# Attention stages software-pipelined across head pairs on PE, ACT and DVE, with PE warm-up matmuls in the attention and split-norm stages

A Trainium2 kernel in raw Bass, reviewed for correctness before it was run.

## The reference

~~~python
import math
import jax, jax.numpy as jnp
from jax import lax
import numpy as np
D_MODEL = 1024
BATCH = 1
SEQ = 1024
DEPTH = 1
MIX_WIDTH = D_MODEL
HG_HEADS = 4
HG_DK = 128
HG_DV = 128
HG_KEY_WIDTH = HG_HEADS * HG_DK
HG_VAL_WIDTH = HG_HEADS * HG_DV
HG_CHUNK = 64
ATT_HEADS = 8
ATT_KV_HEADS = 2
ATT_GROUP = ATT_HEADS // ATT_KV_HEADS
ATT_HD = 64
ATT_Q_WIDTH = ATT_HEADS * ATT_HD
ATT_KV_WIDTH = ATT_KV_HEADS * ATT_HD
WINDOW = 128
ATT_BLOCK = 128
HG_COLS = 2 * HG_KEY_WIDTH + 2 * HG_VAL_WIDTH
ATT_COLS = ATT_Q_WIDTH + 2 * ATT_KV_WIDTH
IN_COLS = HG_COLS + ATT_COLS
D_FF = 2816
CONV_W = 3
EPS = 1e-6
def rmsnorm(x, w, eps=EPS):
    xf = x.astype(jnp.float32)
    inv = lax.rsqrt(jnp.mean(xf * xf, axis=-1, keepdims=True) + eps)
    return (xf * inv * w.astype(jnp.float32)).astype(x.dtype)
def hgrn2_chunkwise(q, k, v, log_f):
    B, S, H, DK = q.shape
    DV = v.shape[-1]
    n = S // HG_CHUNK
    def to_chunks(a):
        return a.astype(jnp.float32).reshape(B, n, HG_CHUNK, H, a.shape[-1]).transpose(1, 0, 3, 2, 4)
    qc, kc, vc, gc = to_chunks(q), to_chunks(k), to_chunks(v), to_chunks(log_f)
    causal = jnp.tril(jnp.ones((HG_CHUNK, HG_CHUNK), dtype=bool))[:, :, None]
    def step(state, inp):
        qi, ki, vi, gi = inp
        b = jnp.cumsum(gi, axis=2)
        rel = b[:, :, :, None, :] - b[:, :, None, :, :]
        decay = jnp.exp(jnp.where(causal, rel, -jnp.inf))
        scores = jnp.einsum('bhtk,bhsk,bhtsk->bhts', qi, ki, decay)
        intra = jnp.einsum('bhts,bhsv->bhtv', scores, vi)
        inter = jnp.einsum('bhtk,bhkv->bhtv', qi * jnp.exp(b), state)
        b_last = b[:, :, -1:, :]
        new_state = state * jnp.exp(b_last)[:, :, 0, :, None] + jnp.einsum(
            'bhsk,bhsv->bhkv', ki * jnp.exp(b_last - b), vi)
        return new_state, intra + inter
    state0 = jnp.zeros((B, H, DK, DV), jnp.float32)
    _, out = lax.scan(step, state0, (qc, kc, vc, gc))
    return out.transpose(1, 0, 3, 2, 4).reshape(B, S, H, DV)
def sliding_window_attention_with_sinks(q, k, v, sinks):
    B, S = q.shape[0], q.shape[1]
    nb = S // ATT_BLOCK
    scale = 1.0 / math.sqrt(ATT_HD)
    qb = q.astype(jnp.float32).reshape(B, nb, ATT_BLOCK, ATT_KV_HEADS, ATT_GROUP, ATT_HD)
    def band_keys(a):
        ap = jnp.pad(a.astype(jnp.float32), ((0, 0), (ATT_BLOCK, 0), (0, 0), (0, 0)))
        ap = ap.reshape(B, nb + 1, ATT_BLOCK, ATT_KV_HEADS, ATT_HD)
        return jnp.concatenate([ap[:, :-1], ap[:, 1:]], axis=2)
    kb, vb = band_keys(k), band_keys(v)
    scores = jnp.einsum('bnqhgd,bnkhd->bnhgqk', qb, kb) * scale
    qi = jnp.arange(ATT_BLOCK)[:, None]
    kj = jnp.arange(2 * ATT_BLOCK)[None, :]
    dist = qi + ATT_BLOCK - kj
    band = (dist >= 0) & (dist < WINDOW)
    key_pos = jnp.arange(nb)[:, None] * ATT_BLOCK + jnp.arange(2 * ATT_BLOCK)[None, :] - ATT_BLOCK
    mask = band[None] & (key_pos >= 0)[:, None, :]
    scores = jnp.where(mask[None, :, None, None], scores, -jnp.inf)
    sink = sinks.astype(jnp.float32).reshape(ATT_KV_HEADS, ATT_GROUP)[None, None, :, :, None, None]
    m = jnp.maximum(jnp.max(scores, axis=-1, keepdims=True), sink)
    p = jnp.exp(scores - m)
    denom = jnp.sum(p, axis=-1, keepdims=True) + jnp.exp(sink - m)
    out = jnp.einsum('bnhgqk,bnkhd->bnqhgd', p / denom, vb)
    return out.reshape(B, S, ATT_HEADS * ATT_HD)
def causal_depthwise_conv(a, w, b):
    C = a.shape[-1]
    y = lax.conv_general_dilated(
        a, w[:, None, :].astype(a.dtype), window_strides=(1,), padding=[(CONV_W - 1, 0)],
        dimension_numbers=('NWC', 'WIO', 'NWC'), feature_group_count=C)
    return y + b.astype(a.dtype)
def first_inputs(seed: int = 0) -> dict:
    key = jax.random.key(seed)
    ks = jax.random.split(key, 16)
    f32 = jnp.float32
    nrm = lambda k, shape, s: jax.random.normal(k, shape, f32) * s
    return {
        "x": jax.random.normal(ks[0], (BATCH, SEQ, D_MODEL), f32),
        "norm_mix_w": 1.0 + nrm(ks[1], (DEPTH, D_MODEL), 0.02),
        "w_in": nrm(ks[2], (DEPTH, D_MODEL, IN_COLS), D_MODEL ** -0.5),
        "b_attn": nrm(ks[3], (DEPTH, ATT_COLS), 0.02),
        "lb_logits": nrm(ks[4], (DEPTH + 1, HG_KEY_WIDTH), 0.1),
        "hg_norm_w": 1.0 + nrm(ks[5], (DEPTH, HG_DV), 0.02),
        "sinks": nrm(ks[6], (DEPTH, ATT_HEADS), 0.5),
        "w_out": nrm(ks[7], (DEPTH, MIX_WIDTH, D_MODEL), MIX_WIDTH ** -0.5),
        "norm_ffn_w": 1.0 + nrm(ks[8], (DEPTH, D_MODEL), 0.02),
        "w_gate": nrm(ks[9], (DEPTH, D_MODEL, D_FF), D_MODEL ** -0.5),
        "w_up": nrm(ks[10], (DEPTH, D_MODEL, D_FF), D_MODEL ** -0.5),
        "conv_w": nrm(ks[11], (DEPTH, CONV_W, D_FF), CONV_W ** -0.5),
        "conv_b": nrm(ks[12], (DEPTH, D_FF), 0.02),
        "w_down": nrm(ks[13], (DEPTH, D_FF, D_MODEL), D_FF ** -0.5),
        "final_norm_w": 1.0 + nrm(ks[14], (D_MODEL,), 0.02),
    }
def first_block(x, norm_mix_w, w_in, b_attn, lb_logits, hg_norm_w, sinks, w_out,
              norm_ffn_w, w_gate, w_up, conv_w, conv_b, w_down, final_norm_w):
    B, S, _ = x.shape
    lb_all = jnp.cumsum(jax.nn.softmax(lb_logits.astype(jnp.float32), axis=0), axis=0)[:DEPTH]
    h = x
    for l in range(DEPTH):
        u = rmsnorm(h, norm_mix_w[l])
        proj = u @ w_in[l]
        hq, hf, hi, hg, att = jnp.split(
            proj, [HG_KEY_WIDTH, 2 * HG_KEY_WIDTH, 2 * HG_KEY_WIDTH + HG_VAL_WIDTH, HG_COLS], axis=-1)
        lb = lb_all[l]
        f = lb + (1.0 - lb) * jax.nn.sigmoid(hf.astype(jnp.float32))
        log_f = jnp.log(f).reshape(B, S, HG_HEADS, HG_DK)
        k_hg = (1.0 - f).reshape(B, S, HG_HEADS, HG_DK)
        q_hg = hq.astype(jnp.float32).reshape(B, S, HG_HEADS, HG_DK) * (HG_DK ** -0.5)
        v_hg = hi.reshape(B, S, HG_HEADS, HG_DV)
        o_hg = hgrn2_chunkwise(q_hg, k_hg, v_hg, log_f)
        o_hg = rmsnorm(o_hg, hg_norm_w[l]).reshape(B, S, HG_VAL_WIDTH)
        o_hg = (o_hg * jax.nn.silu(hg.astype(jnp.float32))).astype(h.dtype)
        att = att + b_attn[l]
        aq, ak, av = jnp.split(att, [ATT_Q_WIDTH, ATT_Q_WIDTH + ATT_KV_WIDTH], axis=-1)
        o_att = sliding_window_attention_with_sinks(
            aq.reshape(B, S, ATT_HEADS, ATT_HD),
            ak.reshape(B, S, ATT_KV_HEADS, ATT_HD),
            av.reshape(B, S, ATT_KV_HEADS, ATT_HD),
            sinks[l]).astype(h.dtype)
        mix = jnp.concatenate([o_hg, o_att], axis=-1)
        h = h + mix @ w_out[l]
        v = rmsnorm(h, norm_ffn_w[l])
        gate = causal_depthwise_conv(v @ w_gate[l], conv_w[l], conv_b[l])
        h = h + (jax.nn.silu(gate) * (v @ w_up[l])) @ w_down[l]
    return rmsnorm(h, final_norm_w)
POOL_WINDOWS = (2, 4, 8, 16)
N_POOL_GROUPS = len(POOL_WINDOWS)
POOL_GROUP_DIM = D_MODEL // 8
POOL_W = N_POOL_GROUPS * POOL_GROUP_DIM
FOX_HEADS = 8
FOX_HEAD_DIM = 64
FOX_W = FOX_HEADS * FOX_HEAD_DIM
Q_BLOCK = 128
OFF_POOL = 0
OFF_Q = OFF_POOL + POOL_W
OFF_K = OFF_Q + FOX_W
OFF_V = OFF_K + FOX_W
OFF_F = OFF_V + FOX_W
OFF_GP = OFF_F + FOX_HEADS
OFF_GF = OFF_GP + D_MODEL
IN_W = OFF_GF + D_MODEL
N_MEM = 256
X_HEADS = 4
X_HEAD_DIM = 128
X_W = X_HEADS * X_HEAD_DIM
CONV_WIDTH = 3
RMS_EPS = 1e-6
def rms_norm(x, g):
    xf = x.astype(jnp.float32)
    y = xf * lax.rsqrt(jnp.mean(xf * xf, axis=-1, keepdims=True) + RMS_EPS)
    return (y * g.astype(jnp.float32)).astype(x.dtype)
def shift_right(z, n):
    return jnp.pad(z, ((0, 0), (n, 0), (0, 0)))[:, : z.shape[1]]
def pool_mixer(u, pool_w, pool_scale):
    B, S, _ = u.shape
    uf = u.astype(jnp.float32)
    cs = jnp.cumsum(uf, axis=1)
    t = jnp.arange(S)
    outs = []
    for g, w in enumerate(POOL_WINDOWS):
        sl = slice(g * POOL_GROUP_DIM, (g + 1) * POOL_GROUP_DIM)
        csg = cs[..., sl]
        cnt = jnp.minimum(t + 1, w).astype(jnp.float32)[None, :, None]
        outs.append((csg - shift_right(csg, w)) / cnt - uf[..., sl])
    pooled = jnp.stack(outs, axis=2).astype(u.dtype)
    mixed = jnp.einsum("bsgc,gcd->bsgd", pooled, pool_w).reshape(B, S, POOL_W)
    return mixed * pool_scale
def fox_attention(q, k, v, log_f):
    B, S, H, Dh = q.shape
    nb = S // Q_BLOCK
    scale = 1.0 / math.sqrt(Dh)
    cT = jnp.cumsum(log_f.astype(jnp.float32), axis=1).transpose(0, 2, 1)
    qb = q.reshape(B, nb, Q_BLOCK, H, Dh).transpose(1, 0, 2, 3, 4)
    cb = cT.reshape(B, H, nb, Q_BLOCK).transpose(2, 0, 1, 3)
    kpos = jnp.arange(S)
    def one_block(args):
        qi, ci, bi = args
        s = jnp.einsum("bqhd,bkhd->bhqk", qi, k, preferred_element_type=jnp.float32) * scale
        s = s + ci[..., :, None] - cT[:, :, None, :]
        qpos = bi * Q_BLOCK + jnp.arange(Q_BLOCK)
        s = jnp.where(kpos[None, :] <= qpos[:, None], s, -jnp.inf)
        p = jax.nn.softmax(s, axis=-1)
        return jnp.einsum("bhqk,bkhd->bqhd", p.astype(v.dtype), v)
    out = lax.map(one_block, (qb, cb, jnp.arange(nb)))
    return out.transpose(1, 0, 2, 3, 4).reshape(B, S, H * Dh)
def mem_attention(h, mem_n, w_xq, w_xkv, w_xo):
    B, S, _ = h.shape
    M = mem_n.shape[1]
    q = (h @ w_xq).reshape(B, S, X_HEADS, X_HEAD_DIM)
    kv = mem_n @ w_xkv
    k = kv[..., :X_W].reshape(B, M, X_HEADS, X_HEAD_DIM)
    v = kv[..., X_W:].reshape(B, M, X_HEADS, X_HEAD_DIM)
    s = jnp.einsum("bqhd,bmhd->bhqm", q, k, preferred_element_type=jnp.float32) / math.sqrt(X_HEAD_DIM)
    p = jax.nn.softmax(s, axis=-1)
    o = jnp.einsum("bhqm,bmhd->bqhd", p.astype(v.dtype), v).reshape(B, S, X_W)
    return o @ w_xo
def conv_ffn(h, w_up, conv_w, conv_b, w_down):
    z = h @ w_up
    zc = conv_w[2] * z + conv_w[1] * shift_right(z, 1) + conv_w[0] * shift_right(z, 2) + conv_b
    g, u = zc[..., :D_FF], zc[..., D_FF:]
    return (jax.nn.gelu(g, approximate=True) * u) @ w_down
def second_inputs(seed: int = 0) -> dict:
    key = jax.random.key(seed)
    ks = jax.random.split(key, 32)
    L, D = DEPTH, D_MODEL
    f32 = jnp.float32
    def nrm(k, shape, fan_in):
        return jax.random.normal(k, shape, f32) * (fan_in ** -0.5)
    def gain(k):
        return 1.0 + 0.05 * jax.random.normal(k, (L, D), f32)
    b_forget = (jnp.linspace(1.0, 5.0, FOX_HEADS, dtype=f32)[None, :]
                + 0.1 * jax.random.normal(ks[5], (L, FOX_HEADS), f32))
    return {
        "x": jax.random.normal(ks[0], (BATCH, SEQ, D), f32),
        "mem": jax.random.normal(ks[1], (BATCH, N_MEM, D), f32),
        "mix_pre_g": gain(ks[2]),
        "mix_post_g": gain(ks[3]),
        "w_in": nrm(ks[4], (L, D, IN_W), D),
        "b_forget": b_forget,
        "pool_w": nrm(ks[6], (L, N_POOL_GROUPS, POOL_GROUP_DIM, POOL_GROUP_DIM), POOL_GROUP_DIM),
        "pool_scale": 1.0 + 0.1 * jax.random.normal(ks[7], (L, POOL_W), f32),
        "w_pool_br": nrm(ks[8], (L, POOL_W, D), POOL_W),
        "w_fox_br": nrm(ks[9], (L, FOX_W, D), FOX_W),
        "w_mix_out": nrm(ks[10], (L, D, D), D),
        "xa_pre_g": gain(ks[11]),
        "xa_post_g": gain(ks[12]),
        "mem_g": gain(ks[13]),
        "w_xq": nrm(ks[14], (L, D, X_W), D),
        "w_xkv": nrm(ks[15], (L, D, 2 * X_W), D),
        "w_xo": nrm(ks[16], (L, X_W, D), X_W),
        "ffn_pre_g": gain(ks[17]),
        "ffn_post_g": gain(ks[18]),
        "w_up": nrm(ks[19], (L, D, 2 * D_FF), D),
        "conv_w": nrm(ks[20], (L, CONV_WIDTH, 2 * D_FF), CONV_WIDTH),
        "conv_b": 0.01 * jax.random.normal(ks[21], (L, 2 * D_FF), f32),
        "w_down": nrm(ks[22], (L, D_FF, D), D_FF),
    }
def second_block(x, mem, mix_pre_g, mix_post_g, w_in, b_forget, pool_w, pool_scale,
              w_pool_br, w_fox_br, w_mix_out, xa_pre_g, xa_post_g, mem_g, w_xq, w_xkv,
              w_xo, ffn_pre_g, ffn_post_g, w_up, conv_w, conv_b, w_down):
    B, S, _ = x.shape
    for l in range(DEPTH):
        h = rms_norm(x, mix_pre_g[l])
        z = h @ w_in[l]
        u_pool = z[..., OFF_POOL:OFF_Q]
        q = z[..., OFF_Q:OFF_K].reshape(B, S, FOX_HEADS, FOX_HEAD_DIM)
        k = z[..., OFF_K:OFF_V].reshape(B, S, FOX_HEADS, FOX_HEAD_DIM)
        v = z[..., OFF_V:OFF_F].reshape(B, S, FOX_HEADS, FOX_HEAD_DIM)
        log_f = jax.nn.log_sigmoid((z[..., OFF_F:OFF_GP] + b_forget[l]).astype(jnp.float32))
        gate_pool = jax.nn.sigmoid(z[..., OFF_GP:OFF_GF])
        gate_fox = jax.nn.sigmoid(z[..., OFF_GF:])
        y_pool = pool_mixer(u_pool, pool_w[l], pool_scale[l]) @ w_pool_br[l]
        y_fox = fox_attention(q, k, v, log_f) @ w_fox_br[l]
        merged = gate_pool * y_pool + gate_fox * y_fox
        x = x + rms_norm(merged @ w_mix_out[l], mix_post_g[l])
        h = rms_norm(x, xa_pre_g[l])
        mem_n = rms_norm(mem, mem_g[l])
        x = x + rms_norm(mem_attention(h, mem_n, w_xq[l], w_xkv[l], w_xo[l]), xa_post_g[l])
        h = rms_norm(x, ffn_pre_g[l])
        x = x + rms_norm(conv_ffn(h, w_up[l], conv_w[l], conv_b[l], w_down[l]), ffn_post_g[l])
    return x
def setup_inputs(seed=0):
    out = dict(first_inputs(seed))
    for name, value in second_inputs(seed + 1).items():
        if name != "x":
            out[name + "_2"] = value
    return out
def reference(
    x, norm_mix_w, w_in, b_attn, lb_logits, hg_norm_w, sinks, w_out, norm_ffn_w, w_gate, w_up,
    conv_w, conv_b, w_down, final_norm_w, mem_2, mix_pre_g_2, mix_post_g_2, w_in_2, b_forget_2,
    pool_w_2, pool_scale_2, w_pool_br_2, w_fox_br_2, w_mix_out_2, xa_pre_g_2, xa_post_g_2,
    mem_g_2, w_xq_2, w_xkv_2, w_xo_2, ffn_pre_g_2, ffn_post_g_2, w_up_2, conv_w_2, conv_b_2,
    w_down_2,
):
    x = first_block(
        x, norm_mix_w, w_in, b_attn, lb_logits, hg_norm_w, sinks, w_out, norm_ffn_w, w_gate,
        w_up, conv_w, conv_b, w_down, final_norm_w,
    )
    return second_block(
        x, mem_2, mix_pre_g_2, mix_post_g_2, w_in_2, b_forget_2, pool_w_2, pool_scale_2,
        w_pool_br_2, w_fox_br_2, w_mix_out_2, xa_pre_g_2, xa_post_g_2, mem_g_2, w_xq_2, w_xkv_2,
        w_xo_2, ffn_pre_g_2, ffn_post_g_2, w_up_2, conv_w_2, conv_b_2, w_down_2,
    )
_drawn_inputs = setup_inputs
def setup_inputs(seed=0):
    import zlib
    import numpy as np
    out = dict(_drawn_inputs(seed))
    spreads = {}
    factors = {'b_attn': 3.208,
     'hg_norm_w': 4.715,
     'sinks': 8.0,
     'norm_ffn_w': 3.562,
     'conv_b': 4.933,
     'conv_b_2': 8.0}
    for name, (base, spread) in spreads.items():
        noise = np.random.default_rng([zlib.crc32(name.encode()), seed]).standard_normal(out[name].shape)
        drawn = base * np.exp(spread * noise) if base else spread * noise
        out[name] = __import__('jax').numpy.asarray(drawn.astype(out[name].dtype))
    for name, factor in factors.items():
        out[name] = (out[name] * factor).astype(out[name].dtype)
    return out
~~~

## The kernel before

This version passed the check below.

Parts that the change does not touch are left out, as marked.

~~~python
from contextlib import ExitStack
import concourse.bass as bass
from concourse import mybir
F32 = mybir.dt.float32
F32R = mybir.dt.float32r
BF16 = mybir.dt.bfloat16
I32 = mybir.dt.int32
U8 = mybir.dt.uint8
ALU = mybir.AluOpType
ACT = mybir.ActivationFunctionType
AX = mybir.AxisListType
P = 128
T = 1024
D = 1024
KT = D // P
HALF = 512
CH = 256
DFF = 2816
FG = DFF // CH
NBLK = T // P
MEM = 256
EPS = 1e-6
NEG = -1e30
HG = 4
LEVELS = 7
HG_SCALE = 128 ** -0.5
PARAM_ROWS = [
# ... lines 28 to 34 left out
PCOL = {}
# ... lines 36 to 40 left out
N_CONSTS = 27
N_PARAM_DMAS = sum(len(r) for r in PARAM_ROWS)
def weight_segments(a):
# ... lines 44 to 48 left out
    w_xq, w_xkv, w_xo = (tiles(a[n]) for n in ("w_xq_2", "w_xkv_2", "w_xo_2"))
    def cols(w, base, step, n=CH):
        return lambda i: w[:, :, bass.ds(i * step + base, n)]
    def rows(w, base):
# ... lines 53 to 82 left out
def program(nc, a, out):
    segments = weight_segments(a)
    bases = segment_bases(segments)
    def use(name, pos, i):
        slot = segments[name][1][pos][0]
        assert [s for s, _ in segments[name][1]].count(slot) == 1
        return bases[name][slot] + i
    def loop(e, n):
        return nc.Fori(0, n, engines=(e.engine,), hint_back_edge=True)
    def iterate(e, n, body):
# ... lines 93 to 97 left out
    with ExitStack() as ctx:
        def sb(name, shape, dt=F32):
            return ctx.enter_context(nc.sbuf_tensor(name, shape, dt))
        def sem(name):
            return ctx.enter_context(nc.semaphore(name))
        def dram(name, shape):
            return nc.dram_tensor(name, shape, F32, kind="Internal").ap()
        XT = sb("XT", [P, KT, T])
        UH = sb("UH", [P, KT, T], F32R)
        UL = sb("UL", [P, KT, T], F32R)
# ... lines 108 to 110 left out
        SC = sb("SC", [P, 6144])
# ... lines 112 to 129 left out
        PS = ctx.enter_context(nc.psum_tensor("PS", [P, 8, HALF], F32))
# ... lines 131 to 166 left out
        stages = []
        class Stage:
            def __init__(self, name):
                self.name = name
                self.index = len(stages) + 1
                stages.append(self)
                self.setup()
            def count(self, what, total):
                name = f"{type(self).__name__.lower()}_{what}"
                if name not in shared:
                    shared[name] = [sem(name), 0]
                semaphore, base = shared[name]
                shared[name][1] += total
                return Count(semaphore, base)
            def setup(self): pass
            def ready(self, k): return None
            def tensor(self, pe): pass
            def scalar(self, act): pass
            def vector(self, dve): pass
            follows = False
            def after(self, e):
                if self.index > 1 and not self.follows:
                    e.wait_ge(pe_stage, self.index - 1)
                    e.wait_ge(act_stage, self.index - 1)
                    e.wait_ge(dve_stage, self.index - 1)
        def apart(e):
            e.sem_inc(passed[e.engine], 1)
        def feature_tiles(pe, seg, pos, i, full, free, n, kt=KT, ntok=T, nf=2, u0=0, u_ready=None):
            slot = segments[seg][1][pos][0]
            width = nf * P
            pe.wait_ge(w_ready[slot], use(seg, pos, i) + 2)
            H = wh[slot][:, 0:kt * width].rearrange("p (k n) -> p k n", k=kt)
            L = wl[slot][:, 0:kt * width].rearrange("p (k n) -> p k n", k=kt)
            step = min(ntok, HALF)
            def product(f, k, b):
                for j, (w, u) in enumerate(((H, UH), (H, UL), (L, UH))):
                    for h in range(ntok // step):
                        mm = pe.matmul(pair(b)[:, h * step:(h + 1) * step], w[:, k, f * P:f * P + P],
                                       u[:, u0 + k, h * step:(h + 1) * step],
                                       start=(k == 0 and j == 0), stop=(k == kt - 1 and j == 2))
                if k == kt - 1:
                    mm.then_inc(full.sem, 1)
            if nf == 2:
                pe.wait_ge(*free(n + 2))
                for k in range(kt):
                    if u_ready is not None:
                        pe.wait_ge(*u_ready(k + 1))
                    for f in range(2):
                        product(f, k, 2 * pos + f)
            else:
                for f in range(nf):
                    pe.wait_ge(*free(n + f + 1))
                    for k in range(kt):
                        product(f, k, f % 2)
            pe.drain().then_inc(w_free[slot], 1)
        def token_tiles(pe, seg, pos, full, free, n, ntt, bias_row=None, width=CH, c0=0):
            slot = segments[seg][1][pos][0]
            pe.wait_ge(w_ready[slot], use(seg, pos, 0) + 2)
            H = wh[slot][:].rearrange("p (k n) -> p k n", k=KT)
            L = wl[slot][:].rearrange("p (k n) -> p k n", k=KT)
# ... lines 227 to 239 left out
        class Setup(Stage):
            def setup(self):
                self.prm_loaded, self.p_full, self.v = self.count("prm_loaded", 0), self.count("p_full", 1), self.count("v", 0)
            def scalar(self, act):
                prow = XTf[:, 0:512].rearrange("p (t n) -> p t n", t=4)
                act.wait_ge(consts_ready, 1)
                for t, names in enumerate(PARAM_ROWS):
                    for name, n in names:
# ... lines 248 to 258 left out
                        act.dma_start(prow[at:at + n, t, :], src).then_inc(self.prm_loaded.sem, 16)
                act.dma_start(small[0:1, 64:72], a["sinks"]).then_inc(self.prm_loaded.sem, 16)
                act.dma_start(small[0:8, 72:73], a["b_forget_2"].rearrange("o n -> n o")).then_inc(self.prm_loaded.sem, 16)
            def tensor(self, pe):
# ... lines 263 to 266 left out
                for t in range(4):
                    pe.transpose(PS[:, 6, t * P:(t + 1) * P], XTf[:, t * P:(t + 1) * P], ident[:])
                pe.matmul(PS[:, 7, 0:8], ones[0:1, :], small[0:1, 64:72], start=True, stop=True).then_inc(self.p_full.sem, 1)
            def vector(self, dve):
                n = [0]
# ... lines 272 to 296 left out
        class TurnIn(Stage):
# ... lines 298 to 303 left out
            def scalar(self, act):
# ... lines 305 to 308 left out
                for h in range(parts):
                    for k in range(KT):
                        n = h * KT + k
                        act.wait_ge(*self.full(n + 1))
                        act.activation(self.dst[:, k, h * HALF:h * HALF + nb * P], PS[:, n % 2, 0:nb * P],
                                       ACT.Copy).then_inc(self.free.sem, 1)
                    if h + 1 < parts:
                        act.dma_start(sc(0, nb * D).rearrange("p (b n) -> p b n", b=nb), rows[h + 1]).then_inc(self.loaded.sem, 16)
# ... lines 317 to 329 left out
        class SetupBound(Stage):
            def setup(self):
                self.e, self.v = self.count("e", 1), self.count("v", 4)
            def scalar(self, act):
                act.activation(sm[:, 12:20], sm[:, 4:12], ACT.Exp).then_inc(self.e.sem, 1)
            def vector(self, dve):
                dve.wait_ge(*self.e(1))
                dve.tensor_tensor(sm[:, 20:24], sm[:, 12:16], sm[:, 16:20], ALU.add).then_inc(self.v.sem, 1)
                dve.wait_ge(*self.v(1))
                dve.reciprocal(sm[:, 24:28], sm[:, 20:24]).then_inc(self.v.sem, 1)
                dve.wait_ge(*self.v(2))
                dve.tensor_tensor(lb, sm[:, 12:16], sm[:, 24:28], ALU.mult).then_inc(self.v.sem, 1)
                dve.tensor_tensor(omlb, sm[:, 16:20], sm[:, 24:28], ALU.mult).then_inc(self.v.sem, 1)
        class Norm(Stage):
            def __init__(self, name, weight, mode, src=None, n=T, store=False, before=None, fused=False):
                self.weight, self.mode, self.n, self.store = weight, mode, n, store
                self.src = XT if src is None else src
# ... lines 347 to 368 left out
            def scalar(self, act):
                for k in range(KT):
                    if self.before is not None:
                        act.wait_ge(*self.before.ready(k))
                    if k >= 2:
                        act.wait_ge(*(self.sq_used(k - 1) if self.sums_on_pe else self.acc(max(1, k - 2))))
                    act.activation(self.sq[k % 2], self.src[:, k, :], ACT.Square).then_inc(self.sq_ready.sem, 1)
                if self.mode == "post":
                    act.dma_start(UH[:].bitcast(F32), xres.rearrange("(k p) t -> p k t", p=P)).then_inc(self.res.sem, 16)
                if self.store:
                    act.dma_start(xres.rearrange("(k p) t -> p k t", p=P), XT[:]).then_inc(self.stored.sem, 16)
                act.wait_ge(*self.sq_used(KT if self.sums_on_pe else 1))
                act.activation(self.lnv, pair(0)[:, 0:self.n], ACT.Ln, bias=eps, scale=1.0 / D).then_inc(self.ln.sem, 1)
                act.wait_ge(*self.ln(1))
                act.activation(self.rstd, self.lnv, ACT.Exp, scale=-0.5).then_inc(self.rstd_ready.sem, 1)
                if self.mode == "split":
                    for k in range(KT):
                        act.wait_ge(*self.u_ready(k + 1))
                        act.activation(UH[:, k, 0:self.n], self.u[k % 2], ACT.Copy).then_inc(self.hi_ready.sem, 1)
                if self.store:
                    act.wait_ge(*self.stored(16))
            def tensor(self, pe):
                step = min(self.n, HALF)
                if not self.sums_on_pe:
                    pe.wait_ge(*self.acc(KT - 1))
                    for h in range(self.n // step):
                        mm = pe.matmul(PS[:, h, 0:step], ones[:], self.sum[:, h * step:(h + 1) * step], start=True, stop=True)
                    mm.then_inc(self.sq_used.sem, 1)
                    return
                for k in range(KT):
                    pe.wait_ge(*self.sq_ready(k + 1))
                    for h in range(self.n // step):
                        mm = pe.matmul(PS[:, h, 0:step], ones[:], self.sq[k % 2][:, h * step:(h + 1) * step],
                                       start=k == 0, stop=k == KT - 1)
                    mm.then_inc(self.sq_used.sem, 1)
            def accumulate(self, dve, k):
                if k == 0:
                    return
                dve.wait_ge(*self.sq_ready(k + 1))
                if k == 1:
                    dve.tensor_tensor(self.sum, self.sq[0], self.sq[1], ALU.add).then_inc(self.acc.sem, 1)
                else:
                    dve.wait_ge(*self.acc(k - 1))
                    dve.tensor_tensor(self.sum, self.sum, self.sq[k % 2], ALU.add).then_inc(self.acc.sem, 1)
            def vector(self, dve):
                if self.fused:
                    self.accumulate(dve, KT - 1)
                elif not self.sums_on_pe:
                    for k in range(KT):
                        self.accumulate(dve, k)
                dve.wait_ge(*self.rstd_ready(1))
                if self.mode == "post":
                    dve.wait_ge(*self.res(16))
                def lo(k):
                    dve.wait_ge(*self.hi_ready(k + 1))
                    dve.tensor_tensor(UL[:, k, 0:self.n], self.u[k % 2], UH[:, k, 0:self.n].bitcast(F32),
                                      ALU.subtract).then_inc(self.lo_ready.sem, 1)
                def add(k):
                    dve.wait_ge(*self.u_ready(k + 1))
                    dve.tensor_tensor(XT[:, k, :], self.u[k % 2], UH[:, k, :].bitcast(F32), ALU.add).then_inc(self.xn.sem, 1)
                for k in range(KT):
                    if self.mode == "inplace":
                        dve.scalar_tensor_tensor(out=XT[:, k, :], in0=XT[:, k, :], scalar=pc(self.weight, k), in1=self.rstd,
                                                 op0=ALU.mult, op1=ALU.mult).then_inc(self.xn.sem, 1)
                        continue
                    if k >= 2:
                        dve.wait_ge(*(self.lo_ready if self.mode == "split" else self.xn)(k - 1))
                    dve.scalar_tensor_tensor(out=self.u[k % 2], in0=self.src[:, k, :], scalar=pc(self.weight, k),
                                             in1=self.rstd, op0=ALU.mult, op1=ALU.mult).then_inc(self.u_ready.sem, 1)
# ... lines 438 to 441 left out
        class Project(Stage):
# ... lines 443 to 463 left out
            def scalar(self, act):
# ... lines 465 to 468 left out
                for seg, chunks in self.loops:
# ... lines 470 to 472 left out
                    def body(i):
                        for pos, (finish, where, nf) in enumerate(chunks):
                            for f in range(nf):
                                t = pos * 2 + f
                                s = (n + t) % 2
                                act.wait_ge(*self.full(n + (i * per + t) + 1))
                                uses = (n + t) // 2 + i * (per // 2)
                                act.wait_ge(*self.z_stored[s](16 * uses + 16))
                                apart(act)
                                finish(act, self.z[s], pair(2 * pos + f)[:, 0:self.ntok], i, f, self.free)
                                act.drain().then_inc(self.z_done.sem, 1)
                                act.wait_ge(*self.z_done(n + (i * per + t) + 1))
                                act.dma_start(where(i, f), self.z[s]).then_inc(self.z_stored[s].sem, 16)
                    iterate(act, iters, body)
                    n += iters * per
                for s in range(2):
                    act.wait_ge(*self.z_stored[s](16 * ((n + 1 - s) // 2) + 16))
        def finish_with(func, bias=None, scale=1.0):
            def finish(act, o, ps, i, f, free):
                kw = {"bias": bias(i, f)} if bias else {}
                act.activation(o, ps, func, scale=scale, **kw).then_inc(free.sem, 1)
            return finish
        def rows_at(z, base, step):
            return lambda i, f: z[bass.ds(i * step + (base + f * P), P), :]
        class ProjectTokens(Stage):
# ... lines 498 to 505 left out
            def tensor(self, pe):
                n = 0
                for seg, pos, c0, width, where, bias in self.jobs:
# ... lines 509 to 512 left out
                    if self.key and self.key[0:2] == (seg, pos):
                        slot = segments[seg][1][pos][0]
                        H = wh[slot][:].rearrange("p (k n) -> p k n", k=KT)
                        L = wl[slot][:].rearrange("p (k n) -> p k n", k=KT)
# ... lines 517 to 524 left out
            def scalar(self, act):
# ... lines 526 to 529 left out
                for q, (seg, pos, c0, width, where, bias) in enumerate(self.jobs):
# ... lines 531 to 533 left out
                    for t in range(self.ntt):
                        act.wait_ge(*self.full(n + 1))
                        act.activation(st[:, t, :], PS[:, 4 + n % 4, 0:width], ACT.Copy).then_inc(self.free.sem, 1)
                        n += 1
                    act.wait_ge(*self.free(n + 4))
                    act.dma_start(self.dest[:, where:where + width].rearrange("(t p) n -> p t n", p=P), st).then_inc(self.stored.sem, 16)
                if self.key:
                    act.wait_ge(*self.kfull(1))
                    act.activation(sc(T, T), pair(0), ACT.Identity, bias=self.key[3]).then_inc(self.kdone.sem, 1)
                    act.wait_ge(*self.kdone(1))
                    act.dma_start(self.key[2], sc(T, T)).then_inc(self.stored.sem, 16)
                act.wait_ge(*self.stored(16 * (len(self.jobs) + (1 if self.key else 0))))
        class OutProduct(Stage):
            def __init__(self, name, seg, nf, kt, residual):
# ... lines 548 to 574 left out
        class FFN(Stage):
# ... lines 576 to 594 left out
            def half_group(self, pe, g, slot, full, u_ready=None):
                pe.wait_ge(w_ready[slot], g + (bases[self.seg + "_head"][slot] + 2))
                H = wh[slot][:].rearrange("p (k n) -> p k n", k=KT)
                L = wl[slot][:].rearrange("p (k n) -> p k n", k=KT)
# ... lines 599 to 620 left out
            def down(self, pe, g):
                pe.wait_ge(w_ready[2], g + (bases[self.seg][2] + 2))
                pe.wait_ge(*self.a_ready(g * 2 + 3))
                H = wh[2][:].rearrange("p (k n) -> p k n", k=2)
                L = wl[2][:].rearrange("p (k n) -> p k n", k=2)
# ... lines 626 to 650 left out
            def scalar(self, act):
                def gates(g):
                    for f in range(2):
# ... lines 654 to 657 left out
                        apart(act)
                        act.activation(self.g[f], pair(f), ACT.Identity, bias=b, scale=w2).then_inc(self.tap.sem, 1)
                        act.wait_ge(*self.c2(n + 1))
                        act.activation(self.g[f], self.g[f], ACT.Gelu_apprx_tanh if self.second else ACT.Silu).then_inc(self.gate.sem, 1)
                def ups(g):
                    for f in range(2):
                        n = g * 2 + f
                        if self.second:
# ... lines 666 to 668 left out
                            apart(act)
                            act.activation(self.t, pair(f), ACT.Identity, bias=b, scale=w2).then_inc(self.utap.sem, 1)
                        act.wait_ge(*self.prod(n + 2))
                        act.activation(self.AH[:, f, :], self.p, ACT.Copy).then_inc(self.hi.sem, 1)
                with loop(act, FG) as g:
                    gates(g)
# ... lines 675 to 732 left out
        class Split(Stage):
            def setup(self):
                self.hi = self.count("hi", KT)
            def scalar(self, act):
                for k in range(KT):
                    act.activation(UH[:, k, :], XT[:, k, :], ACT.Copy).then_inc(self.hi.sem, 1)
            def vector(self, dve):
                for k in range(KT):
                    dve.wait_ge(*self.hi(k + 1))
                    dve.tensor_tensor(UL[:, k, :], XT[:, k, :], UH[:, k, :].bitcast(F32), ALU.subtract)
        class Attend(Stage):
            def __init__(self, name, heads, rows, dv, scale, keys, loads, n_loads, sinks=False):
                self.heads, self.rows, self.dv, self.scale = heads, rows, dv, scale
                self.keys, self.loads, self.n_loads, self.sinks = keys, loads, n_loads, sinks
# ... lines 747 to 760 left out
            def sync(self, sp):
                self.after(sp)
                with loop(sp, self.heads // 2) as i:
                    for s in range(2):
                        sp.wait_ge(*self.o_full(i * 16 + 8 * (s + 1)))
                        apart(sp)
                        self.loads(sp, i * 2 + s, s, self)
            def tensor(self, pe):
                pe.sem_inc(self.pt_full.sem, 2)
                pe.sem_inc(self.o_full.sem, 16)
                def scores(i, t):
                    s, b = t // 8, t % 8
                    k0, nk, masks = self.keys(b)
                    if b == 0:
                        pe.wait_ge(*self.loaded[s](i * (16 * self.n_loads) + 16 * self.n_loads))
                    pe.wait_ge(*self.exp_done(i * 16 + (t + 1)))
                    ps = pair(t % 2)
                    last = nk * P
                    for c in range(0, last, HALF):
                        e = min(c + HALF, last)
                        inside = [m for m in masks if c <= m[0] * P < e]
                        for j, (kb, m) in enumerate(inside):
                            pe.matmul(ps[:, kb * P:(kb + 1) * P], identb[:], bmask[:, m, :], start=j == 0,
                                      stop=False, skip_group_check=True)
                        mm = pe.matmul(ps[:, c:e], self.Q[s][0:self.rows, b * P:(b + 1) * P],
                                       self.K[s][0:self.rows, k0 * P + c:k0 * P + e], start=not inside, stop=True,
                                       skip_group_check=True)
                    mm.then_inc(self.s_full.sem, 1)
                def turn(i, u):
                    nk = self.keys(u % 8)[1]
                    pe.wait_ge(*self.exp_done(i * 16 + (u + 3)))
                    pe.wait_ge(*self.pt_copied(i * 16 + (u + 1)))
                    for j in range(nk):
                        tr = pe.transpose(pair(2)[:, j * P:(j + 1) * P], self.Pb[u % 2][:, j * P:(j + 1) * P], ident[:])
                    tr.then_inc(self.pt_full.sem, 1)
                def values(i, u):
                    s, b = u // 8, u % 8
                    k0, nk, _ = self.keys(b)
                    V = self.V[s].rearrange("p (b n) -> p b n", n=self.dv)
                    pe.wait_ge(*self.pt_copied(i * 16 + (u + 2)))
                    pe.wait_ge(*self.o_free(i * 16 + (u + 1)))
                    for j in range(nk):
                        mm = pe.matmul(PS[:, 6 + u % 2, 0:self.dv], self.PT[u % 2][:, j * P:(j + 1) * P],
                                       V[:, k0 + j, :], start=j == 0, stop=j == nk - 1)
                    mm.then_inc(self.o_full.sem, 1)
                with loop(pe, self.heads // 2) as i:
                    for t in range(18):
                        if t < 16:
                            scores(i, t)
                        if 1 <= t <= 16:
                            turn(i, t - 1)
                        if t >= 2:
                            values(i, t - 2)
            def scalar(self, act):
                act.sem_inc(self.exp_done.sem, 2)
                act.sem_inc(self.pt_copied.sem, 1)
                with loop(act, self.heads // 2) as i:
                    for t in range(17):
                        if t < 16:
                            nk = self.keys(t % 8)[1]
                            act.wait_ge(*self.m_ready(i * 16 + (t + 1)))
                            act.wait_ge(*self.pt_full(i * 16 + (t + 1)))
                            apart(act)
                            if self.sinks:
                                act.activation(sm[:, 8 + t % 4:9 + t % 4], sm[:, 4 + t % 4:5 + t % 4], ACT.Exp,
                                               bias=psink[:, bass.ds(i * 2 + t // 8, 1)])
                            act.activation(self.Pb[t % 2][:, 0:nk * P], pair(t % 2)[:, 0:nk * P], ACT.Exp,
                                           bias=sm[:, 4 + t % 4:5 + t % 4], scale=self.scale,
                                           accum_out=sm[:, 12 + t % 4:13 + t % 4]).then_inc(self.exp_done.sem, 1)
                        if t >= 1:
                            u = t - 1
                            nk = self.keys(u % 8)[1]
                            act.wait_ge(*self.pt_full(i * 16 + (u + 3)))
                            act.wait_ge(*self.o_full(i * 16 + (u + 15)))
                            act.activation(self.PT[u % 2][:, 0:nk * P], pair(2)[:, 0:nk * P], ACT.Copy)\
                               .then_inc(self.pt_copied.sem, 1)
            def vector(self, dve):
                dve.sem_inc(self.o_free.sem, 2)
                def maximum(i, t):
                    nk = self.keys(t % 8)[1]
                    dve.wait_ge(*self.s_full(i * 16 + (t + 1)))
                    dve.reduce_max(sm[:, t % 4:t % 4 + 1], pair(t % 2)[:, 0:nk * P], AX.X).then_inc(self.mx.sem, 1)
                    dve.wait_ge(*self.mx(i * 16 + (t + 1)))
                    o, x = sm[:, 4 + t % 4:5 + t % 4], sm[:, t % 4:t % 4 + 1]
                    if self.sinks:
                        dve.tensor_scalar(o, x, -self.scale, nsink[:, bass.ds(i * 2 + t // 8, 1)], ALU.mult, ALU.min)\
                           .then_inc(self.m_ready.sem, 1)
                    else:
                        dve.tensor_scalar(o, x, -self.scale, None, ALU.mult).then_inc(self.m_ready.sem, 1)
                def output(i, u):
                    s, b = u // 8, u % 8
                    j = u % 4
                    den = sm[:, 12 + j:13 + j]
                    dve.wait_ge(*self.o_full(i * 16 + (u + 17)))
                    if self.sinks:
                        dve.tensor_tensor(sm[:, 16 + j:17 + j], den, sm[:, 8 + j:9 + j], ALU.add).then_inc(self.den.sem, 1)
                        dve.wait_ge(*self.den(i * 16 + (u + 1)))
                        den = sm[:, 16 + j:17 + j]
                    dve.reciprocal(sm[:, 20 + j:21 + j], den).then_inc(self.inv.sem, 1)
                    dve.wait_ge(*self.inv(i * 16 + (u + 1)))
                    dve.tensor_scalar(self.O[:, b, bass.ds(i * (2 * self.dv) + s * self.dv, self.dv)],
                                      PS[:, 6 + u % 2, 0:self.dv], sm[:, 20 + j:21 + j], None, ALU.mult)\
                       .then_inc(self.o_free.sem, 1)
                with loop(dve, self.heads // 2) as i:
                    for t in range(18):
                        if t < 16:
                            maximum(i, t)
                        if t >= 2:
                            output(i, t - 2)
        class TurnHeads(Stage):
            def __init__(self, name, src, u0):
                self.src, self.u0 = src, u0
                super().__init__(name)
            def setup(self):
                self.full, self.hi, self.free = self.count("full", 4), self.count("hi", 4), self.count("free", 4)
            def tensor(self, pe):
                for k in range(4):
                    if k >= 2:
                        pe.wait_ge(*self.free(k - 1))
                    for b in range(NBLK):
                        tr = pe.transpose(pair(k % 2)[:, b * P:(b + 1) * P], self.src[:, b, k * P:(k + 1) * P], ident[:])
                    tr.then_inc(self.full.sem, 1)
            def scalar(self, act):
                for k in range(4):
                    act.wait_ge(*self.full(k + 1))
                    act.activation(UH[:, self.u0 + k, :], pair(k % 2), ACT.Copy).then_inc(self.hi.sem, 1)
            def vector(self, dve):
                for k in range(4):
                    dve.wait_ge(*self.hi(k + 1))
                    dve.tensor_tensor(UL[:, self.u0 + k, :], pair(k % 2), UH[:, self.u0 + k, :].bitcast(F32),
                                      ALU.subtract).then_inc(self.free.sem, 1)
        class HGRN(Stage):
            def setup(self):
                def s(what):
                    return self.count(what, 0)
                self.loaded, self.head_done = s("loaded"), s("head_done")
# ... lines 897 to 908 left out
            def sync(self, sp):
                self.after(sp)
                with loop(sp, HG) as i:
                    sp.wait_ge(*self.head_done(i + 1))
                    apart(sp)
                    for dst, src in ((self.q, zq1), (self.f, zf1), (self.g, zg1)):
                        sp.dma_start(dst, src[bass.ds(i * P, P), :]).then_inc(self.loaded.sem, 16)
                    sp.dma_start(self.v.rearrange("p (c n) -> p c n", c=NBLK),
                                 v1.rearrange("(c p) n -> p c n", p=P)[:, :, bass.ds(i * P, P)]).then_inc(self.loaded.sem, 16)
            def tensor(self, pe):
                def c(t, n):
# ... lines 920 to 952 left out
            def scalar(self, act):
                with loop(act, HG) as i:
                    act.wait_ge(*self.fk(i * 2 + 1))
                    act.activation(self.E[0], self.f, ACT.Ln).then_inc(self.lnf.sem, 1)
                    for l in range(LEVELS):
                        act.wait_ge(*self.dd(i * 14 + 2 * (l + 1)))
                        act.activation(self.E[l % 2], self.E[l % 2], ACT.Exp).then_inc(self.ex.sem, 1)
                    act.wait_ge(*self.mr(i * LEVELS + LEVELS))
                    act.activation(self.E[0], self.b, ACT.Exp).then_inc(self.e0.sem, 1)
                    act.wait_ge(*self.de(i + 1))
                    act.activation(self.KE, self.KE, ACT.Exp).then_inc(self.ee.sem, 1)
                    act.wait_ge(*self.tk(i + 1))
                    act.activation(self.KET, pair(2), ACT.Copy).then_inc(self.kc.sem, 1)
                    act.wait_ge(*self.oo(i + 1))
                    act.activation(self.o, pair(0), ACT.Square).then_inc(self.sq.sem, 1)
                    act.wait_ge(*self.ss(i + 1))
                    act.activation(self.E[1], pair(1), ACT.Ln, bias=eps, scale=1.0 / P).then_inc(self.l2.sem, 1)
                    act.wait_ge(*self.l2(i + 1))
                    act.activation(self.E[1], self.E[1], ACT.Exp, scale=-0.5).then_inc(self.r2.sem, 1)
                    act.wait_ge(*self.n2(i + 1))
                    apart(act)
                    act.activation(UH[:, bass.ds(i, 1), :], self.M[0], ACT.Copy).then_inc(self.hi.sem, 1)
            def vector(self, dve):
                dve.sem_inc(self.head_done.sem, 1)
# ... lines 977 to 1090 left out
        class Pooling(Stage):
# ... lines 1092 to 1095 left out
            def scalar(self, act):
                act.dma_start(XT[:, 0:4, :], zpqk[0:512, :].rearrange("(k p) t -> p k t", p=P)).then_inc(self.loaded.sem, 16)
                act.dma_start(XT[:, 6, 0:512].rearrange("p (g n) -> p g n", g=4), a["pool_w_2"].rearrange("o g p n -> p (o g) n")).then_inc(self.loaded.sem, 16)
                for g in range(4):
                    act.wait_ge(*self.full(g + 1))
                    act.activation(UH[:, g, :], pair(g % 2), ACT.Copy, scale=pc("pool_scale_2", g)).then_inc(self.hi.sem, 1)
            def tensor(self, pe):
                for g in range(4):
# ... lines 1104 to 1110 left out
            def vector(self, dve):
                n = [0]
                def done(ins):
                    n[0] += 1
                    ins.then_inc(self.v.sem, 1)
                    dve.wait_ge(*self.v(n[0]))
                def split(g):
                    dve.wait_ge(*self.hi(g + 1))
                    dve.scalar_tensor_tensor(out=UL[:, g, :], in0=pair(g % 2), scalar=pc("pool_scale_2", g),
# ... lines 1120 to 1139 left out
        class Branches(Stage):
# ... lines 1141 to 1144 left out
            def tensor(self, pe):
                with loop(pe, 2) as i:
                    for pos in range(2):
                        pe.wait_ge(w_ready[pos], use("branches", pos, i) + 2)
                    for f in range(4):
                        for pos in range(2):
                            H = wh[pos][:].rearrange("p (k n) -> p k n", k=4)
                            L = wl[pos][:].rearrange("p (k n) -> p k n", k=4)
# ... lines 1153 to 1169 left out
            def vector(self, dve):
                dve.sem_inc(self.free.sem, 2)
                dve.sem_inc(self.sum.sem, 2)
                with loop(dve, 4) as i:
                    for s in range(2):
# ... lines 1175 to 1179 left out
                        dve.wait_ge(*self.free(i * 4 + (2 * s + 4)))
                        dve.tensor_tensor(XTf[:, bass.ds(i * (2 * T) + s * T, T)], ga, gb, ALU.add).then_inc(self.sum.sem, 1)
        class TurnOut(Stage):
            def setup(self):
# ... lines 1184 to 1192 left out
            def scalar(self, act):
                for b in range(NBLK):
                    act.wait_ge(*self.full(b + 1))
                    if b >= 4:
                        act.wait_ge(*self.st[b % 4](16))
                    act.activation(sc((b % 4) * T, T), pair(b % 2), ACT.Copy).then_inc(self.free.sem, 1)
                    act.wait_ge(*self.free(b + 1))
                    act.dma_start(out[b * P:(b + 1) * P, :], sc((b % 4) * T, T)).then_inc(self.st[b % 4].sem, 16)
# ... lines 1201 to 1203 left out
        def attn_bias(i, f):
            return prm[:, 0, bass.ds(i * 2 + (battn + f), 1)]
        def copy(scale=1.0):
            return finish_with(ACT.Copy, scale=scale)
        def window_keys(b):
            return (0, 1, [(0, 1)]) if b == 0 else (b - 1, 2, [(0, 0), (1, 1)])
        def window_loads(sp, h, s, st):
            kv = h // 4
            sp.dma_start(st.Q[s][0:64, :], aq1[bass.ds(h * 64, 64), :]).then_inc(st.loaded[s].sem, 16)
            sp.dma_start(st.K[s][0:64, :], ak1[bass.ds(kv * 64, 64), :]).then_inc(st.loaded[s].sem, 16)
            sp.dma_start(st.V[s].rearrange("p (b n) -> p b n", n=64),
                         v1.rearrange("(b p) n -> p b n", p=P)[:, :, bass.ds(kv * 64 + 512, 64)]).then_inc(st.loaded[s].sem, 16)
        def fox_loads(sp, h, s, st):
            q, k, ld = st.Q[s], st.K[s], st.loaded[s]
            sp.dma_start(q[0:64, :], zpqk[bass.ds(h * 64 + 512, 64), :]).then_inc(ld.sem, 16)
            sp.dma_start(q[64:65, :], fc[bass.ds(h, 1), :]).then_inc(ld.sem, 16)
            sp.dma_start(q[65:66, :], onesd[:, :]).then_inc(ld.sem, 16)
            sp.dma_start(k[0:64, :], zpqk[bass.ds(h * 64 + 1024, 64), :]).then_inc(ld.sem, 16)
            sp.dma_start(k[64:65, :], onesd[:, :]).then_inc(ld.sem, 16)
            sp.dma_start(k[65:66, :], fnc[bass.ds(h, 1), :]).then_inc(ld.sem, 16)
            sp.dma_start(st.V[s].rearrange("p (b n) -> p b n", n=64),
                         v2.rearrange("(b p) n -> p b n", p=P)[:, :, bass.ds(h * 64, 64)]).then_inc(ld.sem, 16)
        def mem_loads(sp, h, s, st):
            sp.dma_start(st.Q[s], xq[bass.ds(h * P, P), :]).then_inc(st.loaded[s].sem, 16)
            sp.dma_start(st.K[s][:, 0:MEM], mk[bass.ds(h * P, P), :]).then_inc(st.loaded[s].sem, 16)
            sp.dma_start(st.V[s][:, 0:256].rearrange("p (b n) -> p b n", n=P),
                         mv.rearrange("(b p) n -> p b n", p=P)[:, :, bass.ds(h * P, P)]).then_inc(st.loaded[s].sem, 16)
        memT = XTf[:, 4096:6144].rearrange("p (k t) -> p k t", k=KT)
        Setup("setup")
# ... lines 1233 to 1358 left out
def kernel(**inputs):
# ... lines 1360 to 1364 left out
    for name, value in inputs.items():
        v = np.ascontiguousarray(value)
        arrays["in_" + name] = v
        aps[name] = nc.dram_tensor("in_" + name, v.shape, mybir.dt.from_np(v.dtype), kind="ExternalInput").ap()
    out = nc.dram_tensor("out", (1, T, D), F32, kind="ExternalOutput").ap()
# ... lines 1370 to 1373 left out
~~~

## The change

The attention loops used to drain their three-deep pipeline at the end of every head pair. A helper, `rotated`, now carries the lagged parts over the loop edge, so the first scores, maxima and exponentials of the next pair run while the last blocks of the current pair finish; a prologue and an unrolled last trip complete the schedule. `warm_up` issues 20 throwaway bf16 matmuls into PSUM bank 7 before attention and after the split norms' sums, so that the PE clock is raised when the real matmuls arrive.

~~~diff
--- before.py
+++ after.py
@@ -190,8 +190,30 @@
                     e.wait_ge(act_stage, self.index - 1)
                     e.wait_ge(dve_stage, self.index - 1)
         def apart(e):
             e.sem_inc(passed[e.engine], 1)
+        def warm_up(pe, n):
+            for _ in range(n):
+                pe.matmul(PS[:, 7, 0:3 * P], identb[:], bmask[:].rearrange("p a n -> p (a n)"), start=True, stop=True)
+        def rotated(e, iters, per, parts):
+            depth = max(lag for lag, _ in parts)
+            def step(i, t, last=False):
+                for lag, part in parts:
+                    if 0 <= t - lag < per:
+                        part(i, t - lag)
+                    elif t - lag >= per and not last:
+                        part(i + 1, t - lag - per)
+            for t in range(depth):
+                step(0, t)
+            if iters > 2:
+                with loop(e, iters - 1) as i:
+                    for t in range(depth, per + depth):
+                        step(i, t)
+            else:
+                for t in range(depth, per + depth):
+                    step(0, t)
+            for t in range(depth, per + depth):
+                step(iters - 1, t, last=True)
         def feature_tiles(pe, seg, pos, i, full, free, n, kt=KT, ntok=T, nf=2, u0=0, u_ready=None):
             slot = segments[seg][1][pos][0]
             width = nf * P
             pe.wait_ge(w_ready[slot], use(seg, pos, i) + 2)
@@ -393,15 +415,19 @@
                     pe.wait_ge(*self.acc(KT - 1))
                     for h in range(self.n // step):
                         mm = pe.matmul(PS[:, h, 0:step], ones[:], self.sum[:, h * step:(h + 1) * step], start=True, stop=True)
                     mm.then_inc(self.sq_used.sem, 1)
+                    if self.mode == "split":
+                        warm_up(pe, 20)
                     return
                 for k in range(KT):
                     pe.wait_ge(*self.sq_ready(k + 1))
                     for h in range(self.n // step):
                         mm = pe.matmul(PS[:, h, 0:step], ones[:], self.sq[k % 2][:, h * step:(h + 1) * step],
                                        start=k == 0, stop=k == KT - 1)
                     mm.then_inc(self.sq_used.sem, 1)
+                if self.mode == "split":
+                    warm_up(pe, 20)
             def accumulate(self, dve, k):
                 if k == 0:
                     return
                 dve.wait_ge(*self.sq_ready(k + 1))
@@ -802,39 +828,31 @@
                     for j in range(nk):
                         mm = pe.matmul(PS[:, 6 + u % 2, 0:self.dv], self.PT[u % 2][:, j * P:(j + 1) * P],
                                        V[:, k0 + j, :], start=j == 0, stop=j == nk - 1)
                     mm.then_inc(self.o_full.sem, 1)
-                with loop(pe, self.heads // 2) as i:
-                    for t in range(18):
-                        if t < 16:
-                            scores(i, t)
-                        if 1 <= t <= 16:
-                            turn(i, t - 1)
-                        if t >= 2:
-                            values(i, t - 2)
+                warm_up(pe, 20)
+                rotated(pe, self.heads // 2, 16, [(0, scores), (1, turn), (2, values)])
             def scalar(self, act):
                 act.sem_inc(self.exp_done.sem, 2)
                 act.sem_inc(self.pt_copied.sem, 1)
-                with loop(act, self.heads // 2) as i:
-                    for t in range(17):
-                        if t < 16:
-                            nk = self.keys(t % 8)[1]
-                            act.wait_ge(*self.m_ready(i * 16 + (t + 1)))
-                            act.wait_ge(*self.pt_full(i * 16 + (t + 1)))
-                            apart(act)
-                            if self.sinks:
-                                act.activation(sm[:, 8 + t % 4:9 + t % 4], sm[:, 4 + t % 4:5 + t % 4], ACT.Exp,
-                                               bias=psink[:, bass.ds(i * 2 + t // 8, 1)])
-                            act.activation(self.Pb[t % 2][:, 0:nk * P], pair(t % 2)[:, 0:nk * P], ACT.Exp,
-                                           bias=sm[:, 4 + t % 4:5 + t % 4], scale=self.scale,
-                                           accum_out=sm[:, 12 + t % 4:13 + t % 4]).then_inc(self.exp_done.sem, 1)
-                        if t >= 1:
-                            u = t - 1
-                            nk = self.keys(u % 8)[1]
-                            act.wait_ge(*self.pt_full(i * 16 + (u + 3)))
-                            act.wait_ge(*self.o_full(i * 16 + (u + 15)))
-                            act.activation(self.PT[u % 2][:, 0:nk * P], pair(2)[:, 0:nk * P], ACT.Copy)\
-                               .then_inc(self.pt_copied.sem, 1)
+                def probs(i, t):
+                    nk = self.keys(t % 8)[1]
+                    act.wait_ge(*self.m_ready(i * 16 + (t + 1)))
+                    act.wait_ge(*self.pt_full(i * 16 + (t + 1)))
+                    apart(act)
+                    if self.sinks:
+                        act.activation(sm[:, 8 + t % 4:9 + t % 4], sm[:, 4 + t % 4:5 + t % 4], ACT.Exp,
+                                       bias=psink[:, bass.ds(i * 2 + t // 8, 1)])
+                    act.activation(self.Pb[t % 2][:, 0:nk * P], pair(t % 2)[:, 0:nk * P], ACT.Exp,
+                                   bias=sm[:, 4 + t % 4:5 + t % 4], scale=self.scale,
+                                   accum_out=sm[:, 12 + t % 4:13 + t % 4]).then_inc(self.exp_done.sem, 1)
+                def turned(i, u):
+                    nk = self.keys(u % 8)[1]
+                    act.wait_ge(*self.pt_full(i * 16 + (u + 3)))
+                    act.wait_ge(*self.o_full(i * 16 + (u + 15)))
+                    act.activation(self.PT[u % 2][:, 0:nk * P], pair(2)[:, 0:nk * P], ACT.Copy)\
+                       .then_inc(self.pt_copied.sem, 1)
+                rotated(act, self.heads // 2, 16, [(0, probs), (1, turned)])
             def vector(self, dve):
                 dve.sem_inc(self.o_free.sem, 2)
                 def maximum(i, t):
                     nk = self.keys(t % 8)[1]
@@ -860,14 +878,9 @@
                     dve.wait_ge(*self.inv(i * 16 + (u + 1)))
                     dve.tensor_scalar(self.O[:, b, bass.ds(i * (2 * self.dv) + s * self.dv, self.dv)],
                                       PS[:, 6 + u % 2, 0:self.dv], sm[:, 20 + j:21 + j], None, ALU.mult)\
                        .then_inc(self.o_free.sem, 1)
-                with loop(dve, self.heads // 2) as i:
-                    for t in range(18):
-                        if t < 16:
-                            maximum(i, t)
-                        if t >= 2:
-                            output(i, t - 2)
+                rotated(dve, self.heads // 2, 16, [(0, maximum), (2, output)])
         class TurnHeads(Stage):
             def __init__(self, name, src, u0):
                 self.src, self.u0 = src, u0
                 super().__init__(name)
~~~

## The check

The check is the build for the chip, then a run in the instruction-level simulator with its race detector on. The run must end, and the outputs must be finite and agree with the reference within bounds. The ways it can end:

A. it passes
B. a data race: two accesses to the same memory (SBUF, PSUM or DRAM) that nothing orders, a PSUM bank conflict among them
C. a semaphore race: a wait that different increments can meet, or an increment or clear that is not ordered with a wait and can change what the wait sees
D. deadlock or hang: instructions wait on each other for ever, whether the build finds the cycle, the simulator stops, or the run times out
E. NaN or inf turns up in an output or on the way
F. wrong values: finite, but they differ from the reference by more than the check allows
G. a read of memory that was never written or still holds another tile's data, or an access out of bounds
H. the build refuses the kernel: no space, an operand or instruction that the hardware rules do not allow, or a check of the builder such as low-precision accumulation
I. the chip stops the program with an error

## The review, before the run

**Schedule.** PE has depth 2.
- The prologue gives scores(0,0), then scores(0,1) and turn(0,0).
- The body runs t = 2..17. At t = 16 it does scores(i+1,0), turn(i,15), values(i,14). At t = 17 it does scores(i+1,1), turn(i+1,0), values(i,15).
- The next trip starts with scores(i+1,2), turn(i+1,1), values(i+1,0).
- With `last=True` nothing of trip `iters` is issued.

Each part runs exactly once per (i, t). Eight heads give 4 pairs: 3 loop trips plus the tail. Four heads give 2 pairs and take the unrolled branch. ACT (depth 1) and DVE (depth 2) come out the same way. Semaphore totals therefore do not change, and the shared bases of later Attend stages stay right.

**Waits over the boundary.** Let g = 16i + t. Every threshold is linear in g, and the moduli 2 and 4 divide 16, so the boundary is an ordinary step.
- `exp_done(g+1)` with its initial 2 means probs(g-2) is done, so `pair(t % 2)` is free.
- `pt_full(g+1)` with 2 means turn(g-2) is done, so `Pb` is free.
- `o_full(u+15)` with 16 means values(g-2) is done, so `PT` is free.
- `o_free(u+1)` with 2 means output(g-2) is done, so bank 6 or 7 is free.
- `sm` columns cycle by four. probs(g) waits for maximum(g), which DVE issues after output(g-3), so output(g-4) has read its columns. maximum(g+4) follows scores(g+4), which waited for probs(g+2).

**Loads against early scores.** This is the one part tied to i.
- scores(i+1,0) waits for `loaded[0]`. SP issues those loads at `o_full(i * 16 + 8 * (s + 1))`, which means values(i,7), reached at PE step 9. The scores come at step 16, so there is no cycle.
- Slot 1 needs values(i,15), at step 17. Its first reader, scores(i+1,8), is at global step 24.
- Slot 0 is not overwritten again until values(i+1,7). Q, K and V are safe, and `loaded` never mixes two trips.

**Deadlock.** probs(i+1,0) now precedes turned(i,15) on ACT. It needs scores(i+1,0), which needs only probs(i,14) and the loads. turn(i,15) needs probs(i,15) and turned(i,14), both from ACT step 15. This is the order already used inside a trip.

**Indices.** `(i + 1) * 16 + c` is a scaled sum of a loop value. Project already uses that form in `16 * uses + 16`. `psink` and `nsink` reach at most column 7. `output` is never called with i+1.

**Warm-up, bank 7.**
- In Attend it runs at stage entry, after the stage waits in `after`. Bank 7 is next written by values(0,1) on the same engine.
- In Norm it follows the wait for all of `sq_ready` or `acc(KT - 1)`. Where a norm overlaps its producer, ACT's squares waited for `before.ready(k)` for every k, so bank 7 should have been evacuated by then.
- `sq_used` is incremented before the warm-up, and ACT's `Ln` reads `pair(0)`, which is banks 0 and 1.
- `start=True` clears the accumulate bits of the whole bank, and matmul writes land in issue order (the Trainium skill, "PSUM — Partial Sum Buffer"). No group in bank 7 is open then, and later users start their own.
- Values are finite: `NEG` is -1e30, and the result is never read.

**Least trust.** `warm_up` writes `PS[:, 7, 0:3 * P]` from all of `bmask`. That requires `bmask` to be three blocks wide, all written. The visible code uses only `bmask[:, m, :]` with m 0 and 1, and the declaration is left out. Two blocks would be a shape refusal; an unwritten third would be a bad read. PE also reads `bmask` earlier than before, at the first split norm. PE must already have synchronised with the constants for `ident` in Setup, and ACT waits for `consts_ready` there. The norm's `rstd` and `lnv` locations are also hidden; `SC` has room for them. The literal 3 looks taken from the declaration.

**Numerics.** The attention arithmetic and its order per block are unchanged.

Chances: A 0.85, B 0.04, C 0.01, D 0.02, E 0.01, F 0.01, G 0.02, H 0.04, I 0.00.

Forecast: A

## The result

The version passed the check.

## Which parts matter

Each of these was run through the same check:

- the change without its part at lines 397 to 397 (from `return`) of the kernel before: passed the check
- the change without its part at lines 817 to 836 (from `with loop(act, self.heads // 2) as i:`) of the kernel before: passed the check

## Why

Every wait among PE, ACT and DVE in the shown attention code is linear in the block number g = 16i + t, so for these waits the trip edge becomes an ordinary step. `rotated` issues each part once per (i, t). On PE the depth is 2.
- Steps 0 and 1 form the prologue.
- The body runs steps 2 to 17, and its last two call the leading parts with `i + 1`.
- The tail runs the last trip with `last=True`, which suppresses any call for trip `iters`. Without that flag PE would be given a wait for loads of a trip that `sync` never issues (not run).

**Loads.** This is the place where the trip still matters. PE order in step 16 is scores(i+1,0), turn(i,15), values(i,14).
- scores(i+1,0) waits on `loaded[s](i * (16 * self.n_loads) + 16 * self.n_loads)`.
- SP issues the slot 0 load at `o_full(i * 16 + 8 * (s + 1))`. For trip i+1 that is 16i+24. The initial 16 leave 16i+8, which is values(i,7), issued in step 9.
- The slot 1 load for trip i+1 needs 16i+32, so values(i,15), in step 17. Its first reader, scores(i+1,8), comes seven steps later.
- If slot 0 had been held until values(i,15), scores(i+1,0) would stand ahead of the instruction that frees it, and PE would deadlock (not run).

**Reused buffers.**
- `exp_done(i * 16 + (t + 1))` with its initial 2 means probs(g-2) has read `pair(t % 2)`.
- `o_free(i * 16 + (u + 1))` with its initial 2 means output(g-2) has left bank 6 or 7.
- `pt_full(i * 16 + (t + 1))` frees `Pb`, and `o_full(i * 16 + (u + 15))` frees `PT`.
- The two- and four-way indices divide 16, so they do not jump at the edge. A `per` that was not a multiple of 4 would break that.

**ACT order.** The old loop runs turned(i,15) before probs(i+1,0), and the new one reverses them. The run with the old ACT loop kept, beside the new PE and DVE schedules, also passed. The counts agree:
- turned(i,15) waits for turn(i,15) and values(i,13). turn(i,15) itself waits only for probs(i,15) and turned(i,14), and scores(i+1,0), ahead of it on PE, waits for probs(i,14) and the loads.
- probs(i+1,0) needs maximum(i+1,0) and turn(i,14).

Neither waits for the other, so both orders are legal.

**Warm-up.** It writes bank 7 and increments nothing.
- In Attend the next writer of bank 7 is values(0,1), on the same engine, with `start=j == 0`, so the columns that attention reads there are overwritten; the rest of the throwaway result stays and is not read by the stage.
- In Norm, `mm.then_inc(self.sq_used.sem, 1)` comes before it, and ACT's `Ln` reads `pair(0)`. Warming up in bank 0 or 1 would have met that read (not run).
- Leaving out the warm-up before `return` also passed, so correctness does not depend on it there.

**What is not settled.** The other two warm-ups were not left out on their own. The pass shows that `bmask` takes the three-block view. The lines that declare and fill it, and the last reader of bank 7 before an overlapped norm, are left out. The runs say nothing about speed.

## On a chip

The pass leaves open whether the warm-up matmuls pay for themselves. The Trainium skill, "TensorE: Matmul & The Clock Gate", says the activity window is free-running and about 3.4 µs long, so the phase varies from run to run, and nothing shown measures this kernel on a chip.

## The review in hindsight

The forecast of A was right. The deciding step was to write each threshold in g, "so the boundary is an ordinary step", and then to treat the loads separately as "the one part tied to i", with PE steps 9, 16, 17 and 24 counted out. The ACT reversal was also argued from the actual waits, and the run with the old ACT loop agrees with that argument.

The least trusted place, the width of `bmask`, proved sound. It could not be closed from the shown lines, and the review said so.

One small gap is real. The prologue, the two-pair branch and the tail pass Python integers for `i` into `bass.ds` and the semaphore counts, where the old attention loops always passed a loop value. The review checked the scaled sum `(i + 1) * 16 + c` and did not mention the plain integer case. The pass settles it.

## What to carry to other kernels

When a pipelined loop is carried over its trip edge, rewrite every wait in a global step number and check that every buffer modulus divides the trip length. Then look for waits still tied to the trip, such as loads, and, where the instruction that releases them runs on the same engine as the new early reader, check that it stands ahead of that reader. Check also that the last trip issues nothing for a trip that does not exist. For dummy matmuls, check that their bank has no open group, no data still to be read where they write, and no concurrent access by ACT or DVE: a start clears the accumulate bits of the whole bank in the quadrants it writes, the write destroys what was there, and two engines in one bank and quadrant at once collide (the Trainium skill, "PSUM — Partial Sum Buffer").
